# A change to a kernel

A Trainium2 kernel in Tile. Each change is traced through the code before it is run; then its result is given, and at the end why.

## The inputs

From the reference program:

~~~python
D_MODEL = 1024
BATCH = 1
SEQ = 1024
DEPTH = 1
A_HEADS = 4
A_HEAD_DIM = 64
A_WIDTH = A_HEADS * A_HEAD_DIM
IDX_HEADS = 4
IDX_DIM = 64
TOPK_MAX = 256
B_GROUPS = 4
B_WIDTH = 256
B_GROUP_DIM = B_WIDTH // B_GROUPS
CHUNK = 128
C_HEADS = 4
C_HEAD_DIM = 32
C_V_DIM = 2 * C_HEAD_DIM
C_WIDTH = C_HEADS * C_V_DIM
N_BRANCH = 3
D_FF = 4 * D_MODEL
Q_BLOCK = 128
EPS = 1e-6
NEG = -1e30
IN_SIZES = (
    A_WIDTH, A_WIDTH, A_WIDTH,
    IDX_HEADS * IDX_DIM, IDX_DIM, IDX_HEADS,
    2 * B_WIDTH,
    C_HEADS * 2 * C_HEAD_DIM,
    C_HEADS * 2 * C_HEAD_DIM,
    C_WIDTH,
    N_BRANCH * D_MODEL,
)
N_IN = sum(IN_SIZES)
kernel_name = "hybrid_dsa_gmlp_diffattn_gated"
_first_inputs = setup_inputs
_narrow_inputs = setup_inputs
~~~

The reference program's inputs, by name, type and shape:

~~~text
x: float32 [1, 1024, 1024]
attn_norm_g: float32 [1, 1024]
w_in: float32 [1, 1024, 5444]
idx_k_norm_g: float32 [1, 64]
idx_k_norm_b: float32 [1, 64]
sgu_norm_g: float32 [1, 256]
sgu_norm_b: float32 [1, 256]
sgu_w_s: float32 [1, 4, 128, 128]
sgu_b_s: float32 [1, 4, 128]
diff_lambda: float32 [1, 4, 32]
diff_subln_g: float32 [1, 64]
w_branch_a: float32 [1, 256, 1024]
w_branch_b: float32 [1, 256, 1024]
w_branch_c: float32 [1, 256, 1024]
w_out: float32 [1, 1024, 1024]
mlp_norm_g: float32 [1, 1024]
w_ff1: float32 [1, 1024, 4096]
w_ff2: float32 [1, 4096, 1024]
final_norm_g: float32 [1024]
~~~

## The kernel

This version passes the check below. Parts that the changes do not touch are left out, as marked.

~~~python
import math
from contextlib import ExitStack
import concourse.bass as bass
import concourse.tile as tile
from concourse import mybir
from concourse.masks import make_identity
# ... lines 7 to 12 stand in the diff
P = 128
S = 1024
D = 1024
NT = S // P
KC = D // P
# ... lines 18 to 25 left out
O_AQ, O_AK, O_AV, O_IQ, O_IK, O_B, O_CQ, O_CK, O_CV, O_G = (
    0, 256, 512, 768, 1024, 1092, 1604, 1860, 2116, 2372)
IKW = 68
def trunk_kernel(tc, x, attn_g, w_in, ikg, ikb, sgug, sgub, sguw, sgubs, dlam, dsub,
                 wba, wbb, wbc, w_out, mlp_g, w_ff1, w_ff2, fin_g, out):
    nc = tc.nc
    x, w_in, sguw, sgubs, dlam = x[0], w_in[0], sguw[0], sgubs[0], dlam[0]
    w_br = {"a": wba[0], "b": wbb[0], "c": wbc[0]}
    w_out, w_ff1, w_ff2, out = w_out[0], w_ff1[0], w_ff2[0], out[0]
    with ExitStack() as top:
        cst = top.enter_context(tc.tile_pool(name="cst", bufs=1, reuse_waits="tile"))
        bigctx = top.enter_context(ExitStack())
# ... lines 38 to 49 stand in the diff
            br, bh, bl = bufs
            shape = [P, kc, nb]
            sz = "%d" % (kc * nb)
            raw = pool.tile(shape, F32, name="wr", tag="wr" + sz, bufs=br)
            dma(raw, src[k0:k0 + kc * P, c0:c0 + nb].rearrange("(k p) n -> p k n", p=P))
            H = pool.tile(shape, F32R, name="wh", tag="wh" + sz, bufs=bh)
            L = pool.tile(shape, F32R, name="wl", tag="wl" + sz, bufs=bl)
            nc.scalar.copy(H, raw)
            nc.gpsimd.tensor_tensor(L, raw, hi(H), op=ALU.subtract)
            return H, L
        def mm(ps, pairs):
            n = len(pairs)
            for i, (st, mv) in enumerate(pairs):
                nc.tensor.matmul(ps, st, mv, start=(i == 0), stop=(i == n - 1))
        def split_pairs(chunks):
            pairs = []
# ... lines 66 to 72 stand in the diff
        nc.vector.memset(nhalf, -0.5)
        def rstd_of(ms, shape, name):
            r = small(shape, name)
            nc.gpsimd.tensor_tensor(r, ms, nhalf[:, 0:shape[1]], op=ALU.pow)
# ... lines 77 to 84 left out
        def to_T(hn, i, TH, TL, tpool):
            half, c = divmod(i, 4)
            for cg in range(2):
                tp = tpool.tile([P, 4, P], F32, name="tp", tag="tp")
                for k in range(4):
                    nc.tensor.transpose(tp[:, k, :], hn[:, (4 * cg + k) * P:(4 * cg + k + 1) * P], ident)
                dH = TH[half][:, 4 * cg:4 * cg + 4, c * P:(c + 1) * P]
                dL = TL[half][:, 4 * cg:4 * cg + 4, c * P:(c + 1) * P]
                nc.scalar.copy(dH, tp)
                nc.vector.tensor_tensor(dL, tp, hi(dH), op=ALU.subtract)
        def big_pair(name):
# ... lines 96 to 124 stand in the diff
                return load_slab(wp, w_in, 0, c0, 8, P, W1)
            xts = []
            g_bc = stk("g_bc", F32)
            for i in range(NT):
                xt = ebuf("xt") if i % 2 == 0 else ebuf("xt")
                dma(xt, x[i * P:(i + 1) * P, :])
# ... lines 131 to 177 stand in the diff
                nc.vector.bn_stats(st6, ikn[:, i, :])
                nc.vector.bn_aggr(mv[:, i, :], st6)
                store_v(ps, "c", i)
            cm = p1.tile([P, 2 * S], BF16, name="cm")
# ... lines 182 to 189 stand in the diff
            sb_bc = p1.tile([P, 256], F32, name="sb_bc")
            dma(sg_bc, sgug[0].partition_broadcast(P))
            dma(sb_bc, sgub[0].partition_broadcast(P))
            subg = p1.tile([P, 1], F32, name="subg")
# ... lines 194 to 202 stand in the diff
            for i in range(NT):
                nc.vector.tensor_scalar(ikn[:, i, :], ikn[:, i, :], mv[:, i, 0:1], ikrs[:, i:i + 1],
                                        op0=ALU.subtract, op1=ALU.mult)
            nc.vector.tensor_tensor(ikn, ikn, ikg_bc.unsqueeze(1).to_broadcast([P, NT, 64]), op=ALU.mult)
            nc.vector.tensor_tensor(ikn, ikn, ikb_bc.unsqueeze(1).to_broadcast([P, NT, 64]), op=ALU.add)
            KS1 = stk("iKH")
            KS2 = stk("iKL")
            for g in range(2):
                tp = pst.tile([P, 4, P], F32, name="tp", tag="tp")
# ... lines 212 to 218 left out
            def new_scr(name):
                return [[dram.tile([P, S], F32, name="%s%d%d" % (name, j, l)) for l in range(2)] for j in range(2)]
            def proj_T(c0, scr, lo0=0):
                for jt in range(2):
                    w_ = load_st(c0 + jt * P)
                    for half in range(2):
                        lo = lo0 if half == 0 else 0
# ... lines 226 to 233 stand in the diff
                        dma(scr[jt][0][:, cs], hi(H[:, 0:w]))
                        dma(scr[jt][1][:, cs], hi(L[:, 0:w]))
                        yield
# ... lines 237 to 247 left out
            def cmask(i, n):
                return cm[:, S - P * i:S - P * i + n]
            def index_head(h):
                j, r = divmod(h, 2)
                Q = stk("iQ")
                dma(hi(Q[0:64, 256:S]), iq_s[j][0][r * 64:(r + 1) * 64, 256:S])
# ... lines 254 to 267 stand in the diff
                index_head(h)
            pr = small([P, 2, 32], "lpr", 1)
            nc.vector.tensor_tensor(pr[:, 0, :], lq[:, 0, :], lq[:, 1, :], op=ALU.mult)
            nc.vector.tensor_tensor(pr[:, 1, :], lq[:, 2, :], lq[:, 3, :], op=ALU.mult)
# ... lines 272 to 277 left out
            M = {}
            NQ = len(QT)
            ON_ACT = (7, 4, 3)
            thr = p1.tile([P, NQ], F32, name="selthr")
            def to_float(K, tag):
                t = small([P, NQ], "selt", 2, I32)
                f = small([P, NQ], tag, 2, I32)
# ... lines 285 to 290 stand in the diff
                K = small([P, NQ], "selK", 1, I32)
                nc.vector.memset(K, INT_MIN)
                for b in range(31, -1, -1):
                    cand = small([P, NQ], "selc", 2, I32)
                    if b == 31:
                        nc.vector.memset(cand, 0)
                    else:
                        nc.vector.tensor_scalar(cand, K, 1 << b, None, op0=ALU.bitwise_or)
# ... lines 299 to 305 stand in the diff
                                                 accum_out=cnt[:, a:a + 1])
                        else:
                            nc.vector.tensor_scalar(junk[:, 0:P * (i + 1)], sc[i], th, None,
                                                    op0=ALU.is_lt, op1=ALU.add, accum_out=cnt[:, a:a + 1])
# ... lines 310 to 313 left out
                lo = small([P, NQ], "sello", 1, I32)
                hi_ = small([P, NQ], "selhi", 1, I32)
# ... lines 316 to 323 left out
                nc.vector.tensor_scalar(hi_, hi_, 16, None, op0=ALU.logical_shift_left)
                nc.vector.tensor_tensor(K1, hi_, lo, op=ALU.bitwise_or)
                f1 = to_float(K1, "self")
                cnt = small([P, NQ], "selcnt", 2)
# ... lines 328 to 334 stand in the diff
                nc.vector.tensor_scalar(ge, cnt, float(TOPK), None, op0=ALU.is_ge)
# ... lines 336 to 356 stand in the diff
            def pv_pair(Pt, j, V, finish):
                O = pso.tile([P, 256], F32, name="O", tag="O")
                last = 2 * j + 1
                for m_ in range(j + 1):
                    blocks = [(kt, q) for kt in (2 * m_, 2 * m_ + 1) for q in range(2) if kt <= 2 * j + q]
                    w = len(blocks) * P
                    tp = pst.tile([P, 4, P], F32, name="tp", tag="tp")
                    order = sorted(range(len(blocks)), key=lambda b: -blocks[b][1])
                    def tr(b):
                        kt, q = blocks[b]
                        return nc.tensor.transpose(tp[:, b, :], Pt[q][:, kt * P:(kt + 1) * P], ident)
                    first = tr(order[0])
                    with tc.issue_after(first.ins):
# ... lines 370 to 377 stand in the diff
                        a = 0 if kt == 2 * m_ else 256
                        q0 = P if kt == last else 0
# ... lines 380 to 399 stand in the diff
                for h in range(4):
                    Qs, Ks = [], []
                    for sub in range(2):
                        hs = 2 * h + sub
                        j, r = divmod(hs, 4)
                        Q, Kk = stk("cQ"), stk("cK")
# ... lines 406 to 412 left out
                    for j in range(4):
                        Pt, r1s = [], []
                        for q in range(2):
                            i = 2 * j + q
# ... lines 417 to 428 stand in the diff
                            cc = small([P, 1], "ccc")
                            nc.vector.reciprocal(r1, s1)
                            nc.vector.reciprocal(r2, s2_)
                            nc.vector.scalar_tensor_tensor(cc, s1, neglam, r2, op0=ALU.mult, op1=ALU.mult)
                            nc.vector.scalar_tensor_tensor(E1[:, 0:n], E2[:, 0:n], cc, E1[:, 0:n],
                                                           op0=ALU.mult, op1=ALU.add)
                            Pt.append(E1)
                            r1s.append(r1)
# ... lines 437 to 461 stand in the diff
                                                axis=mybir.AxisListType.X, op=ALU.add)
                        ms = small([P, 4], "oms")
# ... lines 464 to 510 stand in the diff
                    ve = small([P, 1], "veb")
                    nc.vector.bn_stats(st6, gv)
# ... lines 513 to 515 left out
                    nc.vector.tensor_scalar(gv, gv, mv_[:, 0:1], r, op0=ALU.subtract, op1=ALU.mult)
                    nc.gpsimd.tensor_tensor(gv, gv, sg_bc, op=ALU.mult)
# ... lines 518 to 529 stand in the diff
                        ps = mmps()
# ... lines 531 to 585 stand in the diff
                    rs = slice(r * 64, r * 64 + 64)
                    Q, K1, K2 = stk("aQ"), stk("aK1"), stk("aK2")
                    dma(hi(Q[0:64, :]), aq_s[jq][0][rs, :])
# ... lines 589 to 593 left out
                    dma(hi(V), vscr["a"][h].rearrange("p k e -> p (k e)"))
                    for j in range(4):
                        Pt = []
# ... lines 597 to 626 stand in the diff
                        return False
                return True
            def run_all(g):
                while next(g, 0) is None:
                    pass
            sel = selection()
# ... lines 633 to 639 stand in the diff
                more = next(ca, 0) is None
                next(sel, 0)
                next(fill, 0)
                k += 1
# ... lines 644 to 679 stand in the diff
                return psm.tile([P, 512], F32, name="mm2", tag="mm2")
            x3 = [p2.tile([P, D], F32, name="x3_%d" % i) for i in range(NT)]
            h2 = [p2.tile([P, 8, 512], F32R, name="h2H%d" % i) for i in range(2)]
# ... lines 683 to 687 left out
            def wo_pairs(i, slab, k0):
                half, c = divmod(i, 4)
# ... lines 690 to 717 left out
            fp = ph.enter_context(tc.tile_pool(name="fp", bufs=1, reuse_waits="tile", side="right"))
            FG = 4
            NG = D_FF // (FG * P)
            WF = (3, 5, 5)
# ... lines 722 to 760 left out
def kernel(**inputs):
# ... lines 762 to 768 left out
    for name in _INS:
        a = _np.ascontiguousarray(inputs[name])
        arrays[f"in_{name}_dram"] = a
        args.append(nc.dram_tensor(f"in_{name}_dram", a.shape, _mybir.dt.from_np(a.dtype), kind="ExternalInput").ap())
    for i, (shape, dtype) in enumerate(_OUTS):
        dt = _mybir.dt.from_np(_np.dtype(dtype))
        args.append(nc.dram_tensor(f"out_{i}_dram", shape, dt, kind="ExternalOutput").ap())
    with _tile.TileContext(nc) as tc:
        trunk_kernel(tc, *args)
    r = _run(nc, [arrays], core_ids=[0])
    return r.results[0]["out_0_dram"]
~~~

## The check

Each version is built for the chip and then run in the instruction-level simulator with its race detector on. The run must end, and the outputs must be finite and agree with the reference within bounds. A version can fail by a data race, a semaphore race, a deadlock, NaN or inf, wrong values, a read of memory that it has not written, or a refusal by the build. The simulator fills memory that was never written with NaN and refuses most reads of bytes that still belong to an earlier tile. Tile gives a tile its slot at its first write; tiles of one tag take their slots in the order in which the code first writes them, while other ready work may be reordered; a deadlock over slots is found when the kernel is built. The race detector takes semaphore waits and drains, with what follows from them, as order. Queue order serves between TensorE's matmuls and transposes, except in the row-tile case below; on another engine it does not order a compute instruction's write after an earlier compute instruction's read, whatever the distance. It also counts as data races, when nothing orders them, two engines on one PSUM bank and 32-partition quadrant, reads included; two matmuls from different row tiles of one tiling mode into one bank and quadrant; and two Pool instructions in which different Q7 cores both read or both write the same 16 partitions, the cores being counted from each operand's start partition. A wait on an engine's compute instruction covers its earlier compute instructions. Most reads of SBUF or PSUM bytes last written under another tensor's name are refused, padding included.

## Change 1, to the kernel above

~~~diff
--- before.py
+++ after.py
@@ -7,6 +7,7 @@
 F32 = mybir.dt.float32
 F32R = mybir.dt.float32r
 BF16 = mybir.dt.bfloat16
+F16 = mybir.dt.float16
 I32 = mybir.dt.int32
 AF = mybir.ActivationFunctionType
 ALU = mybir.AluOpType
@@ -38,12 +39,12 @@
         big = bigctx.enter_context(tc.tile_pool(name="big", bufs=4, reuse_waits="tile", side="right"))
         wpctx = bigctx.enter_context(ExitStack())
         wp = wpctx.enter_context(tc.tile_pool(name="wp", bufs=1, reuse_waits="tile", side="right"))
-        sm = top.enter_context(tc.tile_pool(name="sm", bufs=1, reuse_waits="tile"))
         dram = top.enter_context(tc.tile_pool(name="dram", bufs=1, space=bass.MemoryType.DRAM))
         def dma(dst, src):
             nc.sync.dma_start(dst, src)
+        spool = [None]
         def small(shape, name, bufs=4, dtype=F32):
-            return sm.tile(shape, dtype, name=name, tag=name, bufs=bufs)
+            return spool[0].tile(shape, dtype, name=name, tag=name, bufs=bufs)
         def hi(t):
             return t.bitcast(F32)
         def load_slab(pool, src, k0, c0, kc, nb, bufs):
@@ -66,7 +67,7 @@
             for sh, sl, mh, ml in chunks:
                 pairs += [(sh, mh), (sh, ml), (sl, mh)]
             return pairs
-        W1 = (2, 2, 2)
+        W1 = (2, 3, 3)
         ident = cst.tile([P, P], F32, name="ident")
         make_identity(nc, ident)
         nhalf = cst.tile([P, 8], F32, name="nhalf")
@@ -96,29 +97,42 @@
             Hs = [big.tile([P, 8, 512], F32R, name=name + "H", tag="big") for _ in range(2)]
             Ls = [big.tile([P, 8, 512], F32R, name=name + "L", tag="big") for _ in range(2)]
             return Hs, Ls
-        m_b = [dram.tile([P, S], F32, name="m_b%d" % j) for j in range(8)]
-        t_g = {z: [dram.tile([P, S], F32, name="t_%s%d" % (z, j)) for j in range(8)] for z in "ac"}
+        t_g = {z: [dram.tile([P, S], F32, name="t_%s%d" % (z, j)) for j in range(8)] for z in "abc"}
+        y_s = {z: [[dram.tile([P, S], F32, name="y_%s%d%d" % (z, l, c)) for c in range(2)] for l in range(2)]
+               for z in "abc"}
         hH, hL = big_pair("h")
         with ExitStack() as ph:
             p1 = ph.enter_context(tc.tile_pool(name="p1", bufs=1, reuse_waits="tile"))
+            spool[0] = p1
             psm = ph.enter_context(tc.tile_pool(name="psm", bufs=3, space=bass.MemoryType.PSUM))
-            pss = ph.enter_context(tc.tile_pool(name="pss", bufs=1, space=bass.MemoryType.PSUM))
+            pss = ph.enter_context(tc.tile_pool(name="pss", bufs=2, space=bass.MemoryType.PSUM))
             pst = ph.enter_context(tc.tile_pool(name="pst", bufs=2, space=bass.MemoryType.PSUM))
             pso = ph.enter_context(tc.tile_pool(name="pso", bufs=1, space=bass.MemoryType.PSUM))
             def stk(name, dtype=F32R):
                 return p1.tile([P, S], dtype, name=name, tag="stk", bufs=6)
-            NE = 3
+            NE = 4
             def ebuf(name, dtype=F32):
                 return p1.tile([P, S], dtype, name=name, tag="E", bufs=NE)
-            def s2(name, shape=(P, 512), dtype=F32):
-                return p1.tile(list(shape), dtype, name=name, tag="s2", bufs=8)
+            def eu(name, dtype=F32):
+                return p1.tile([P, 1088], dtype, name=name, tag="Eu", bufs=2)
+            def ring(tag, bufs, n, dt=F32):
+                def f(name, shape=(P, n), dtype=dt):
+                    return p1.tile(list(shape), dtype, name=name, tag=tag, bufs=bufs)
+                return f
+            st2 = ring("st", 4, 512)
+            g1 = ring("g", 4, 256)
+            pt = ring("pt", 4, 512, F32R)
+            oa = ring("oa", 7, 256)
+            sja = ring("sja", 1, S, BF16)
+            sjd = ring("sjd", 1, S, BF16)
+            sjp = ring("sjp", 1, S, F16)
             YW = 2176
             def ybuf(name, dtype=F32R):
-                return p1.tile([P, YW], dtype, name=name, tag="y", bufs=4)
-            def yT_tiles(name):
-                return [ybuf(name + s)[:, 0:2 * S].rearrange("p (c n) -> p c n", c=2) for s in ("H", "L")]
+                return p1.tile([P, YW], dtype, name=name, tag="y", bufs=2)
             def mmps():
                 return psm.tile([P, 512], F32, name="mm", tag="mm")
+            def spsum():
+                return pss.tile([P, 512], F32, name="S", tag="S")
             def load_cols(c0):
                 return [load_slab(wp, w_in, 512 * i, c0, 4, 256, W1) for i in range(2)]
             def load_st(c0):
@@ -131,47 +145,54 @@
                 xts.append(xt)
                 if i == 0:
                     dma(g_bc, attn_g[0].partition_broadcast(P))
-                    cvk = []
+                    cv_parts = []
+                    for alloc, k0, kn in ((ybuf, 0, 6), (eu, 6, 2)):
+                        pair = [alloc(nm, F32R)[:, 0:kn * 324].rearrange("p (k n) -> p k n", k=kn)
+                                for nm in ("cvH", "cvL")]
+                        cv_parts.append((k0, kn, pair))
                     for s in range(2):
-                        raw = wp.tile([P, 4, 256], F32, name="wr", tag="wr1024", bufs=2)
+                        raw = wp.tile([P, 4, 256], F32, name="wr", tag="wr1024", bufs=W1[0])
                         dma(raw, w_in[512 * s:512 * s + 512, O_CV:O_CV + 256].rearrange("(k p) n -> p k n", p=P))
-                        raw2 = s2("rik", (P, 4, IKW))
+                        raw2 = st2("rik", (P, 4, IKW))
                         dma(raw2, w_in[512 * s:512 * s + 512, O_IK:O_IK + IKW].rearrange("(k p) n -> p k n", p=P))
-                        H = ybuf("cvH")[:, 0:1296].rearrange("p (k n) -> p k n", k=4)
-                        L = ybuf("cvL")[:, 0:1296].rearrange("p (k n) -> p k n", k=4)
-                        for src, lo, hi_ in ((raw, 0, 256), (raw2, 256, 324)):
-                            nc.scalar.copy(H[:, :, lo:hi_], src)
-                            nc.gpsimd.tensor_tensor(L[:, :, lo:hi_], src, hi(H[:, :, lo:hi_]), op=ALU.subtract)
-                        cvk.append((H, L))
+                        for k0, kn, (H, L) in cv_parts:
+                            a, b = max(k0, 4 * s), min(k0 + kn, 4 * s + 4)
+                            if a >= b:
+                                continue
+                            for src, lo, hi_ in ((raw, 0, 256), (raw2, 256, 324)):
+                                sv = src[:, a - 4 * s:b - 4 * s, :]
+                                dH, dL = H[:, a - k0:b - k0, lo:hi_], L[:, a - k0:b - k0, lo:hi_]
+                                nc.scalar.copy(dH, sv)
+                                nc.gpsimd.tensor_tensor(dL, sv, hi(dH), op=ALU.subtract)
+                    cvk = {k: (H[:, k - k0, :], L[:, k - k0, :]) for k0, kn, (H, L) in cv_parts
+                           for k in range(k0, k0 + kn)}
                 junk = stk("junk", F32)
                 rms_apply(xt, g_bc, xt, junk)
                 to_T(xt, i, hH, hL, pst)
-            def tok_chunks(i, slabs, n0=0, n1=256):
+            def cols(slabs):
+                return {k: (slabs[k // 4][0][:, k % 4, :], slabs[k // 4][1][:, k % 4, :]) for k in range(KC)}
+            def tok_chunks(i, ws):
                 half, c = divmod(i, 4)
-                ch = []
-                for k in range(KC):
-                    H, L = slabs[k // 4]
-                    ch.append((hH[half][:, k, c * P:(c + 1) * P], hL[half][:, k, c * P:(c + 1) * P],
-                               H[:, k % 4, n0:n1], L[:, k % 4, n0:n1]))
-                return ch
+                cs = slice(c * P, (c + 1) * P)
+                return [(hH[half][:, k, cs], hL[half][:, k, cs]) + ws[k] for k in range(KC)]
             def tr_chunks(half, w, lo=0):
                 H, L = w
                 return [(H[:, k, :], L[:, k, :], hH[half][:, k, lo:512], hL[half][:, k, lo:512])
                         for k in range(KC)]
             vscr = {"c": dram.tile([4, P, 8, P], F32, name="cvs"), "a": dram.tile([4, P, 8, P], F32, name="avs")}
             def store_v(ps, key, i):
-                vt = s2("vt", (P, 4, 2, 64), F32R)
+                vt = st2("vt", (P, 4, 2, 64), F32R)
                 pv = ps[:, 0:256].rearrange("p (h e) -> p h e", h=4)
                 nc.scalar.copy(vt[:, :, 0, :], pv)
                 nc.vector.tensor_tensor(vt[:, :, 1, :], pv, hi(vt[:, :, 0, :]), op=ALU.subtract)
                 dma(vscr[key].rearrange("h p k e -> p h k e")[:, :, i, :],
                     hi(vt).rearrange("p h l e -> p h (l e)"))
-            ikn = s2("ikn", (P, NT, 64))
+            ikn = sja("ikn", (P, NT, 64), F32)
             wh_sc = p1.tile([P, NT, 4], F32, name="wh_sc")
             mv = p1.tile([P, NT, 2], F32, name="ikmv")
             for i in range(NT):
                 ps = mmps()
-                mm(ps[:, 0:324], split_pairs(tok_chunks(i, cvk, 0, 324)))
+                mm(ps[:, 0:324], split_pairs(tok_chunks(i, cvk)))
                 nc.vector.tensor_copy(ikn[:, i, :], ps[:, 256:320])
                 nc.vector.tensor_copy(wh_sc[:, i, :], ps[:, 320:324])
                 st6 = small([P, 6], "st6")
@@ -182,8 +203,8 @@
             nc.gpsimd.memset(cm, 0.0)
             nc.gpsimd.affine_select(out=cm, in_=cm, compare_op=ALU.is_ge, fill=NEG, base=S,
                                     pattern=[[-1, 2 * S]], channel_multiplier=1)
-            ikg_bc = p1.tile([P, 64], F32, name="ikg_bc")
-            ikb_bc = p1.tile([P, 64], F32, name="ikb_bc")
+            early = sjd("early", (P, 512), F32)
+            ikg_bc, ikb_bc = early[:, 0:64], early[:, 64:128]
             dma(ikg_bc, ikg[0].partition_broadcast(P))
             dma(ikb_bc, ikb[0].partition_broadcast(P))
             sg_bc = p1.tile([P, 256], F32, name="sg_bc")
@@ -194,9 +215,24 @@
             dma(subg[0:64, :], dsub[0].unsqueeze(1))
             dma(subg[64:128, :], dsub[0].unsqueeze(1))
             nc.vector.tensor_scalar(subg, subg, 1.0 - LAM_INIT, None, op0=ALU.mult)
-            lq = p1.tile([P, 4, 32], F32, name="lq")
-            dma(lq.rearrange("p a b -> p (a b)"), dlam.rearrange("a b -> (a b)").partition_broadcast(P))
+            lq = early[:, 128:256].rearrange("p (a b) -> p a b", a=4)
+            dma(early[:, 128:256], dlam.rearrange("a b -> (a b)").partition_broadcast(P))
             neglam = p1.tile([P, 1], F32, name="neglam")
+            wl = st2("wsl", (P, 4, P))
+            dma(wl, sguw.rearrange("g t s -> t g s"))
+            nc.gpsimd.affine_select(out=wl, in_=wl, compare_op=ALU.is_ge, fill=0.0, base=0,
+                                    pattern=[[0, 4], [-1, P]], channel_multiplier=1)
+            wT = p1.tile([P, 4, P], F32, name="wsT")
+            tp = pst.tile([P, 4, P], F32, name="tp", tag="tp")
+            for g in range(4):
+                nc.tensor.transpose(tp[:, g, :], wl[:, g, :], ident)
+            nc.scalar.copy(wT, tp)
+            bsl = small([4, P], "bsl", 1)
+            dma(bsl, sgubs)
+            bsT = p1.tile([P, 4], F32, name="bsT")
+            tp = pst.tile([P, 4, P], F32, name="tp", tag="tp")
+            nc.tensor.transpose(tp[:, 0, 0:4], bsl, ident[0:4, 0:4])
+            nc.scalar.copy(bsT, tp[:, 0, 0:4])
             ikr = small([P, NT], "ikr", 1)
             nc.vector.tensor_scalar(ikr, mv[:, :, 1], EPS, None, op0=ALU.add)
             ikrs = rstd_of(ikr, [P, NT], "ikrs")
@@ -226,8 +262,8 @@
                         w = 512 - lo
                         ps = mmps()
                         mm(ps[:, 0:w], split_pairs(tr_chunks(half, w_, lo)))
-                        H = s2("stH", (P, 512), F32R)
-                        L = s2("stL", (P, 512), F32R)
+                        H = st2("stH", (P, 512), F32R)
+                        L = st2("stL", (P, 512), F32R)
                         nc.scalar.copy(H[:, 0:w], ps[:, 0:w])
                         nc.vector.tensor_tensor(L[:, 0:w], ps[:, 0:w], hi(H[:, 0:w]), op=ALU.subtract)
                         cs = slice(half * 512 + lo, half * 512 + 512)
@@ -254,14 +290,13 @@
                 dma(hi(Q[64:128, 256:S]), iq_s[j][1][r * 64:(r + 1) * 64, 256:S])
                 for i in QT:
                     n = P * (i + 1)
-                    ps = pss.tile([P, S], F32, name="S", tag="S")
+                    r_ = ebuf("ir")
                     for a in range(0, n, 512):
                         b = min(n, a + 512)
-                        nc.tensor.matmul(ps[:, a:b], Q[:, i * P:(i + 1) * P], KS1[:, a:b], start=True, stop=False)
-                        nc.tensor.matmul(ps[:, a:b], Q[0:64, i * P:(i + 1) * P], KS2[0:64, a:b],
-                                         start=False, stop=True)
-                    r_ = ebuf("ir")
-                    nc.scalar.activation(r_[:, 0:n], ps[:, 0:n], AF.Relu, scale=0.0625)
+                        ps = spsum()[:, 0:b - a]
+                        nc.tensor.matmul(ps, Q[:, i * P:(i + 1) * P], KS1[:, a:b], start=True, stop=False)
+                        nc.tensor.matmul(ps, Q[0:64, i * P:(i + 1) * P], KS2[0:64, a:b], start=False, stop=True)
+                        nc.scalar.activation(r_[:, a:b], ps, AF.Relu, scale=0.0625)
                     nc.vector.scalar_tensor_tensor(sc[i], r_[:, 0:n], wh_sc[:, i, h:h + 1],
                                                    cmask(i, n) if h == 0 else sc[i], op0=ALU.mult, op1=ALU.add)
             for h in range(4):
@@ -285,6 +320,8 @@
                 nc.vector.tensor_scalar(t, K, 31, INT_MAX, op0=ALU.arith_shift_right, op1=ALU.bitwise_and)
                 nc.vector.tensor_tensor(f, K, t, op=ALU.bitwise_xor)
                 return f
+            def sjunk(i):
+                return (sja if i in ON_ACT else sjd)("junk")
             def selection():
                 for a, i in enumerate(QT):
                     nc.vector.memset(thr[:, a:a + 1], float(P * (i + 1) - TOPK * (2 if i in ON_ACT else 1)))
@@ -299,7 +336,7 @@
                     f = to_float(cand, "self")
                     cnt = small([P, NQ], "selcnt", 2)
                     for a, i in enumerate(QT):
-                        junk = s2("selj", (P, S), BF16)
+                        junk = sjunk(i)
                         th = f[:, a:a + 1].bitcast(F32)
                         if i in ON_ACT:
                             nc.scalar.activation(junk[:, 0:P * (i + 1)], sc[i], AF.Sign, bias=th, scale=-1.0,
@@ -328,7 +365,7 @@
                 nc.vector.memset(cnt, 0.0)
                 for a, i in enumerate(QT):
                     if i in ON_ACT:
-                        junk = s2("selj", (P, S), BF16)
+                        junk = sjunk(None)
                         nc.vector.tensor_scalar(junk[:, 0:P * (i + 1)], sc[i], f1[:, a:a + 1].bitcast(F32), None,
                                                 op0=ALU.is_ge, op1=ALU.add, accum_out=cnt[:, a:a + 1])
                 ge = small([P, NQ], "selge", 2, I32)
@@ -336,21 +373,25 @@
                 nc.vector.copy_predicated(K, ge, K1)
                 yield
                 tau = to_float(K, "tau")
+                ms_ = [eu("M%d" % k) for k in range(2)]
+                mplace = {6: (ms_[0], 0), 5: (ms_[0], 896), 3: (ms_[0], 1664),
+                          7: (ms_[1], 0), 4: (ms_[1], 1024), 2: (ms_[1], 1664)}
                 for a, i in enumerate(QT):
                     n = P * (i + 1)
                     th = tau[:, a:a + 1].bitcast(F32)
-                    gt = s2("selj", (P, S), BF16)[:, 0:n]
-                    eq = s2("seleq", (P, S), BF16)[:, 0:n]
+                    gt = sja("selgt")[:, 0:n]
+                    eq = sjd("seleq")[:, 0:n]
                     cg = small([P, 1], "selcg", 2)
                     need = small([P, 1], "selneed", 2)
                     nc.vector.tensor_scalar(gt, sc[i], th, None, op0=ALU.is_gt, op1=ALU.add, accum_out=cg)
                     nc.vector.tensor_scalar(eq, sc[i], th, None, op0=ALU.is_equal)
                     nc.vector.tensor_scalar(need, cg, -1.0, float(TOPK), op0=ALU.mult, op1=ALU.add)
-                    pf = ebuf("pf")[:, 0:n]
+                    pf = sjp("pf")[:, 0:n]
                     nc.vector.tensor_tensor_scan(pf, eq, cm[:, 0:n], 0.0, op0=ALU.add, op1=ALU.add)
                     nc.vector.scalar_tensor_tensor(eq, pf, need, eq, op0=ALU.is_le, op1=ALU.mult)
                     nc.vector.tensor_tensor(gt, gt, eq, op=ALU.add)
-                    m = p1.tile([P, n], BF16, name="M%d" % i)
+                    t_, o_ = mplace[i]
+                    m = t_.bitcast(BF16)[:, o_:o_ + n]
                     nc.vector.tensor_scalar(m, gt, -1.0, -NEG, op0=ALU.add, op1=ALU.mult)
                     M[i] = m
                     yield
@@ -370,8 +411,8 @@
                         for b in order[1:]:
                             tr(b)
                     tpf = tp.rearrange("p k n -> p (k n)")
-                    H = s2("ptH", (P, 512), F32R)
-                    L = s2("ptL", (P, 512), F32R)
+                    H = pt("ptH")
+                    L = pt("ptL")
                     nc.scalar.copy(H[:, 0:w], tpf[:, 0:w])
                     nc.vector.tensor_tensor(L[:, 0:w], tpf[:, 0:w], hi(H[:, 0:w]), op=ALU.subtract)
                     for kt in (2 * m_, 2 * m_ + 1):
@@ -380,20 +421,25 @@
                         for part, T in enumerate((H, L)):
                             nc.tensor.matmul(O[:, q0:256], V[:, kt * P:(kt + 1) * P], T[:, a:a + 256 - q0],
                                              start=(kt == 0 and part == 0), stop=(kt == last and part == 1))
-                lo = s2("olo", (64, 256))
+                lo = oa("olo", (64, 256))
                 nc.scalar.copy(lo, O[64:128, :])
                 finish(O, lo)
-            def softmax_tile(ps, n, mask, scale, name):
+            def softmax_tile(logits, n, mask, scale, name):
                 E = ebuf(name)
-                m = small([P, 1], name + "m", 6)
-                nc.vector.tensor_tensor_reduce(out=E[:, 0:n], in0=ps[:, 0:n], in1=mask, op0=ALU.add, op1=ALU.min,
-                                               scale=-scale, scalar=3e38, accum_out=m)
+                m = None
+                for a in range(0, n, 512):
+                    b = min(n, a + 512)
+                    mp = small([P, 1], name + "m", 6)
+                    nc.vector.tensor_tensor_reduce(out=E[:, a:b], in0=logits(a, b), in1=mask[:, a:b], op0=ALU.add,
+                                                   op1=ALU.min, scale=-scale, scalar=3e38, accum_out=mp)
+                    if m is not None:
+                        nc.vector.tensor_tensor(mp, mp, m, op=ALU.min)
+                    m = mp
                 s_ = small([P, 1], name + "s", 6)
                 nc.scalar.activation(E[:, 0:n], E[:, 0:n], AF.Exp, bias=m, scale=-1.0, accum_out=s_)
                 return E, s_
             cq_s, ck_s = new_scr("cq"), new_scr("ck")
             aq_s, ak_s = new_scr("aq"), new_scr("ak")
-            state = {}
             def c_attention():
                 o_s = [dram.tile([P, 4, 256], F32, name="o_s%d" % g) for g in range(2)]
                 scale = 32.0 ** -0.5
@@ -417,12 +463,12 @@
                             n = P * (i + 1)
                             es = []
                             for sub in range(2):
-                                ps = pss.tile([P, S], F32, name="S", tag="S")
-                                for a in range(0, n, 512):
-                                    b = min(n, a + 512)
-                                    nc.tensor.matmul(ps[:, a:b], Qs[sub][:, i * P:(i + 1) * P], Ks[sub][:, a:b],
+                                def logits(a, b, sub=sub, i=i):
+                                    ps = spsum()[:, 0:b - a]
+                                    nc.tensor.matmul(ps, Qs[sub][:, i * P:(i + 1) * P], Ks[sub][:, a:b],
                                                      start=True, stop=True)
-                                es.append(softmax_tile(ps, n, cmask(i, n), scale, "cE"))
+                                    return ps
+                                es.append(softmax_tile(logits, n, cmask(i, n), scale, "cE"))
                             (E1, s1), (E2, s2_) = es
                             r1 = small([P, 1], "cr1", 6)
                             r2 = small([P, 1], "cr2")
@@ -437,25 +483,23 @@
                             if q == 0:
                                 yield
                         def finish(O, lo, j=j, h=h, r1s=r1s):
-                            oT = s2("oT", (64, 256))
+                            oT = oa("oT", (64, 256))
                             nc.vector.tensor_tensor(oT, O[0:64, :], lo, op=ALU.add)
                             tp = pst.tile([P, 4, P], F32, name="tp", tag="tp")
                             for q in range(2):
                                 nc.tensor.transpose(tp[:, q, 0:64], oT[:, q * P:(q + 1) * P], ident[0:64, 0:64])
-                            ot = s2("ot", (P, 2, 64))
+                            ot = oa("ot", (P, 2, 64))
                             for q in range(2):
                                 nc.scalar.activation(ot[:, q, :], tp[:, q, 0:64], AF.Copy, scale=r1s[q])
                             dma(o_s[j // 2][:, 2 * (j % 2):2 * (j % 2) + 2, h * 64:(h + 1) * 64], ot)
                         pv_pair(Pt, j, V, finish)
                         yield
-                yc = yT_tiles("yc")
-                state["c"] = yc
                 for g in range(2):
                     tps = [pst.tile([P, 4, P], F32, name="tp", tag="tp") for _ in range(2)]
                     og = ebuf("og").rearrange("p (i c) -> p i c", i=4)
                     dma(og, o_s[g])
                     for k in range(4):
-                        sq = s2("osq", (P, 256))
+                        sq = oa("osq")
                         ss = small([P, 4], "oss")
                         nc.vector.tensor_tensor(sq, og[:, k, :], og[:, k, :], op=ALU.mult)
                         nc.vector.tensor_reduce(ss, sq.rearrange("p (h e) -> p h e", h=4),
@@ -464,47 +508,33 @@
                         nc.vector.tensor_scalar(ms, ss, 1.0 / 64, EPS, op0=ALU.mult, op1=ALU.add)
                         r = rstd_of(ms, [P, 4], "orstd")
                         ov = og[:, k, :].rearrange("p (h e) -> p h e", h=4)
-                        on = s2("on", (P, 4, 64))
+                        on = oa("on", (P, 4, 64))
                         nc.vector.tensor_tensor(on, ov, r.unsqueeze(2).to_broadcast([P, 4, 64]), op=ALU.mult)
                         onf = on.rearrange("p h e -> p (h e)")
                         for c in range(2):
                             nc.tensor.transpose(tps[c][:, k, :], onf[:, c * P:(c + 1) * P], ident)
                     for c in range(2):
                         tpf = tps[c].rearrange("p k n -> p (k n)")
-                        dH = yc[0][:, c, g * 512:(g + 1) * 512]
-                        dL = yc[1][:, c, g * 512:(g + 1) * 512]
+                        dH, dL = pt("ycH"), pt("ycL")
                         nc.scalar.activation(dH, tpf, AF.Copy, scale=subg)
                         nc.vector.scalar_tensor_tensor(dL, tpf, subg, hi(dH), op0=ALU.mult, op1=ALU.subtract)
+                        for l, d_ in enumerate((dH, dL)):
+                            dma(y_s["c"][l][c][:, g * 512:(g + 1) * 512], hi(d_))
                     yield
             def sgu():
-                wl = s2("wsl", (P, 4, P))
-                dma(wl, sguw.rearrange("g t s -> t g s"))
-                nc.gpsimd.affine_select(out=wl, in_=wl, compare_op=ALU.is_ge, fill=0.0, base=0,
-                                        pattern=[[0, 4], [-1, P]], channel_multiplier=1)
-                wT = s2("wsT", (P, 4, P))
-                tp = pst.tile([P, 4, P], F32, name="tp", tag="tp")
-                for g in range(4):
-                    nc.tensor.transpose(tp[:, g, :], wl[:, g, :], ident)
-                nc.scalar.copy(wT, tp)
-                bsl = small([4, P], "bsl", 1)
-                dma(bsl, sgubs)
-                bsT = p1.tile([P, 4], F32, name="bsT")
-                tp = pst.tile([P, 4, P], F32, name="tp", tag="tp")
-                nc.tensor.transpose(tp[:, 0, 0:4], bsl, ident[0:4, 0:4])
-                nc.scalar.copy(bsT, tp[:, 0, 0:4])
                 def gelu2(ps, dst):
-                    sq = s2("gsq", (P, 256))
+                    sq = g1("gsq")
                     nc.scalar.activation(sq, ps, AF.Square)
                     nc.vector.tensor_scalar(sq, sq, 0.044715, 1.0, op0=ALU.mult, op1=ALU.add)
                     nc.vector.tensor_tensor(sq, sq, ps, op=ALU.mult)
                     nc.scalar.activation(sq, sq, AF.Tanh, scale=GELU_C)
                     nc.vector.scalar_tensor_tensor(dst, sq, 1.0, ps, op0=ALU.add, op1=ALU.mult)
-                vs = load_cols(O_B + 256)
+                vs = cols(load_cols(O_B + 256))
                 vn_s = [dram.tile([P, 4, 256], F32, name="vn_s%d" % g) for g in range(2)]
                 for i in range(NT):
                     ps = mmps()
                     mm(ps[:, 0:256], split_pairs(tok_chunks(i, vs)))
-                    gv = s2("gv", (P, 256))
+                    gv = g1("gv")
                     gelu2(ps[:, 0:256], gv)
                     st6 = small([P, 6], "st6")
                     mv_ = small([P, 2], "mvb")
@@ -518,12 +548,10 @@
                     nc.gpsimd.tensor_tensor(gv, gv, sb_bc, op=ALU.add)
                     dma(vn_s[i // 4][:, i % 4, :], gv)
                     yield
-                us = load_cols(O_B)
-                yb = yT_tiles("yb")
-                state["b"] = yb
+                us = cols(load_cols(O_B))
                 for g2 in range(2):
-                    u = p1.tile([P, S], F32, name="u", tag="Eu", bufs=2).rearrange("p (i c) -> p i c", i=4)
-                    vn = p1.tile([P, S], F32, name="vn", tag="Eu", bufs=2).rearrange("p (i c) -> p i c", i=4)
+                    u = eu("u")[:, 0:S].rearrange("p (i c) -> p i c", i=4)
+                    vn = eu("vn")[:, 0:S].rearrange("p (i c) -> p i c", i=4)
                     dma(vn, vn_s[g2])
                     for k in range(4):
                         i = 4 * g2 + k
@@ -531,55 +559,41 @@
                         mm(ps[:, 0:256], split_pairs(tok_chunks(i, us)))
                         gelu2(ps[:, 0:256], u[:, k, :])
                         yield
+                    yield
                     for g in range(4):
-                        pv = pso.tile([P, 256], F32, name="O", tag="O").rearrange("p (i e) -> p i e", i=4)
-                        nc.tensor.matmul(pv, wT[:, g, :], vn[:, :, g * 64:(g + 1) * 64],
-                                         start=True, stop=True)
+                        pv = mmps()[:, 0:256].rearrange("p (i e) -> p i e", i=4)
+                        nc.tensor.matmul(pv, wT[:, g, :], vn[:, :, g * 64:(g + 1) * 64], start=True, stop=True)
                         uv = u[:, :, g * 64:(g + 1) * 64]
                         nc.vector.scalar_tensor_tensor(uv, pv, bsT[:, g:g + 1], uv, op0=ALU.add, op1=ALU.mult)
+                    yield
                     for c in range(2):
-                        for k2 in range(2):
-                            tp = pso.tile([P, 256], F32, name="O", tag="O")
-                            for k in range(2):
-                                nc.tensor.transpose(tp[:, k * P:(k + 1) * P],
-                                                    u[:, 2 * k2 + k, c * P:(c + 1) * P], ident)
-                            t0 = g2 * 512 + k2 * 256
-                            dH = yb[0][:, c, t0:t0 + 256]
-                            dL = yb[1][:, c, t0:t0 + 256]
-                            nc.scalar.activation(dH, tp, AF.Copy, scale=0.5)
-                            nc.vector.scalar_tensor_tensor(dL, tp, 0.5, hi(dH), op0=ALU.mult, op1=ALU.subtract)
+                        tp = mmps()
+                        for k in range(4):
+                            nc.tensor.transpose(tp[:, k * P:(k + 1) * P], u[:, k, c * P:(c + 1) * P], ident)
+                        yt = [st2("yt", (P, 512), F32R) for _ in range(2)]
+                        nc.scalar.activation(yt[0], tp, AF.Copy, scale=0.5)
+                        nc.vector.scalar_tensor_tensor(yt[1], tp, 0.5, hi(yt[0]), op0=ALU.mult, op1=ALU.subtract)
+                        for l in range(2):
+                            dma(y_s["b"][l][c][:, g2 * 512:(g2 + 1) * 512], hi(yt[l]))
                     yield
             def proj_v(c0, key):
-                slabs = load_cols(c0)
+                slabs = cols(load_cols(c0))
                 for i in range(NT):
                     ps = mmps()
                     mm(ps[:, 0:256], split_pairs(tok_chunks(i, slabs)))
                     store_v(ps, key, i)
                     yield
-            def br_pairs(w, z, half):
-                hs = slice(half * 512, half * 512 + 512)
-                (bH, bL), (yH, yL) = w, state[z]
-                return split_pairs([(bH[:, k, :], bL[:, k, :], yH[:, k, hs], yL[:, k, hs]) for k in range(2)])
-            def load_br(z, j):
-                return load_slab(wp, w_br[z], 0, j * P, 2, P, (1, 2, 2))
             def gates(z, zi):
                 for j in range(8):
                     w_ = load_st(O_G + zi * D + j * P)
-                    bw = load_br(z, j) if z == "b" else None
                     for half in range(2):
                         ps = mmps()
                         mm(ps, split_pairs(tr_chunks(half, w_)))
-                        t = s2("gt")
+                        t = st2("gt")
                         nc.scalar.activation(t, ps, AF.Tanh, scale=0.5)
-                        if z == "b":
-                            pb = mmps()
-                            mm(pb, br_pairs(bw, z, half))
-                            nc.vector.scalar_tensor_tensor(t, t, 1.0, pb, op0=ALU.add, op1=ALU.mult)
-                        dma((m_b if z == "b" else t_g[z])[j][:, half * 512:half * 512 + 512], t)
+                        dma(t_g[z][j][:, half * 512:half * 512 + 512], t)
                         yield
             def a_attention():
-                ya = yT_tiles("ya")
-                state["a"] = ya
                 scale = 64.0 ** -0.5
                 for h in range(4):
                     jq, r = divmod(h, 2)
@@ -597,30 +611,38 @@
                         for q in range(2):
                             i = 2 * j + q
                             n = P * (i + 1)
-                            ps = pss.tile([P, S], F32, name="S", tag="S")
-                            for a in range(0, n, 512):
-                                b = min(n, a + 512)
-                                nc.tensor.matmul(ps[:, a:b], Q[:, i * P:(i + 1) * P], K1[:, a:b],
-                                                 start=True, stop=False)
-                                nc.tensor.matmul(ps[:, a:b], Q[0:64, i * P:(i + 1) * P], K2[0:64, a:b],
+                            def logits(a, b, i=i):
+                                ps = spsum()[:, 0:b - a]
+                                nc.tensor.matmul(ps, Q[:, i * P:(i + 1) * P], K1[:, a:b], start=True, stop=False)
+                                nc.tensor.matmul(ps, Q[0:64, i * P:(i + 1) * P], K2[0:64, a:b],
                                                  start=False, stop=True)
-                            E, s_ = softmax_tile(ps, n, M[i] if i in M else cmask(i, n), scale, "aE")
+                                return ps
+                            E, s_ = softmax_tile(logits, n, M[i] if i in M else cmask(i, n), scale, "aE")
                             rr = small([P, 1], "arr")
                             nc.vector.reciprocal(rr, s_)
                             nc.gpsimd.tensor_scalar(E[:, 0:n], E[:, 0:n], rr, 1.0, op0=ALU.mult, op1=ALU.mult)
                             Pt.append(E)
                         def finish(O, lo, j=j, rs=rs, jq=jq):
-                            yf = s2("yf", (P, 256))
-                            nc.vector.tensor_tensor(yf[rs, :], O[0:64, :], lo, op=ALU.add)
-                            dH = ya[0][rs, jq, j * 256:(j + 1) * 256]
-                            dL = ya[1][rs, jq, j * 256:(j + 1) * 256]
-                            nc.scalar.copy(dH, yf[rs, :])
-                            nc.vector.tensor_tensor(dL, yf[rs, :], hi(dH), op=ALU.subtract)
+                            yf = oa("yf", (64, 256))
+                            yt = [oa("yt", (64, 256), F32R) for _ in range(2)]
+                            nc.vector.tensor_tensor(yf, O[0:64, :], lo, op=ALU.add)
+                            nc.scalar.copy(yt[0], yf)
+                            nc.vector.tensor_tensor(yt[1], yf, hi(yt[0]), op=ALU.subtract)
+                            for l in range(2):
+                                dma(y_s["a"][l][jq][rs, j * 256:(j + 1) * 256], hi(yt[l]))
                         pv_pair(Pt, j, V, finish)
                         yield
             def chain(*gens):
                 for g in gens:
                     yield from g
+            def zipped(*gens):
+                gens = list(gens)
+                while gens:
+                    for g in list(gens):
+                        if next(g, 0) == 0:
+                            gens.remove(g)
+                        else:
+                            yield
             def step(g, n=1):
                 for _ in range(n):
                     if next(g, 0) == 0:
@@ -633,7 +655,8 @@
             for g in (proj_T(O_CQ, cq_s), proj_T(O_CK, ck_s)):
                 for _ in g:
                     step(sel)
-            fill = chain(proj_T(O_AQ, aq_s), proj_T(O_AK, ak_s), proj_v(O_AV, "a"), sgu(), gates("b", 1))
+            fill = chain(zipped(sgu(), chain(proj_T(O_AQ, aq_s), proj_T(O_AK, ak_s), gates("c", 2))),
+                         proj_v(O_AV, "a"), gates("b", 1), gates("a", 0))
             ca = c_attention()
             more, k = True, 0
             while more:
@@ -644,36 +667,54 @@
                 if k % 2:
                     next(fill, 0)
             run_all(sel)
-            run_all(fill)
-            fill = chain(gates("c", 2), gates("a", 0))
             aa = a_attention()
             while next(aa, 0) is None:
                 next(fill, 0)
                 next(fill, 0)
             run_all(fill)
+            yT = {}
+            for z in "bca":
+                if z == "b":
+                    b2 = [ybuf("ybH"), ybuf("ybL")]
+                    tiles = [[t[:, c * S:(c + 1) * S] for c in range(2)] for t in b2]
+                elif z == "c":
+                    tiles = [[stk("ycT") for c in range(2)] for l in range(2)]
+                else:
+                    tiles = [[stk("yaT") for c in range(2)], [ebuf("yaT", F32R) for c in range(2)]]
+                for l in range(2):
+                    for c in range(2):
+                        dma(hi(tiles[l][c]), y_s[z][l][c])
+                yT[z] = tiles
             mH, mL = big_pair("m")
             for j in range(8):
-                wa, wc = load_br("a", j), load_br("c", j)
-                ta, t_c, mb = stk("ta", F32), stk("tc", F32), stk("mb", F32)
-                dma(ta, t_g["a"][j])
-                dma(t_c, t_g["c"][j])
-                dma(mb, m_b[j])
+                bw = {}
+                for z in "bca":
+                    raw, bH, bL = g1("wr", (P, 2, P)), oa("wh", (P, 2, P), F32R), oa("wl", (P, 2, P), F32R)
+                    dma(raw, w_br[z][:, j * P:(j + 1) * P].rearrange("(k p) n -> p k n", p=P))
+                    nc.scalar.copy(bH, raw)
+                    nc.gpsimd.tensor_tensor(bL, raw, hi(bH), op=ALU.subtract)
+                    bw[z] = bH, bL
                 for half in range(2):
                     hs = slice(half * 512, half * 512 + 512)
-                    pc, pa = mmps(), mmps()
-                    mm(pc, br_pairs(wc, "c", half))
-                    mm(pa, br_pairs(wa, "a", half))
-                    c_, a_ = t_c[:, hs], ta[:, hs]
-                    nc.vector.scalar_tensor_tensor(c_, c_, 1.0, pc, op0=ALU.add, op1=ALU.mult)
-                    nc.gpsimd.tensor_tensor(c_, c_, mb[:, hs], op=ALU.add)
-                    nc.vector.scalar_tensor_tensor(a_, a_, 1.0, pa, op0=ALU.add, op1=ALU.mult)
-                    nc.gpsimd.tensor_tensor(a_, a_, c_, op=ALU.add)
+                    acc = None
+                    for z in "bca":
+                        (bH, bL), (yH, yL) = bw[z], yT[z]
+                        t = (st2("tg") if z != "c" else pt("tg", dtype=F32))
+                        dma(t, t_g[z][j][:, hs])
+                        ps = mmps()
+                        mm(ps, split_pairs([(bH[:, k, :], bL[:, k, :], yH[k][:, hs], yL[k][:, hs])
+                                            for k in range(2)]))
+                        nc.vector.scalar_tensor_tensor(t, t, 1.0, ps, op0=ALU.add, op1=ALU.mult)
+                        if acc is not None:
+                            nc.gpsimd.tensor_tensor(t, t, acc, op=ALU.add)
+                        acc = t
                     dH = mH[half][:, j, :]
-                    nc.scalar.activation(dH, a_, AF.Copy, scale=0.5)
-                    nc.vector.scalar_tensor_tensor(mL[half][:, j, :], a_, 0.5, hi(dH),
+                    nc.scalar.activation(dH, acc, AF.Copy, scale=0.5)
+                    nc.vector.scalar_tensor_tensor(mL[half][:, j, :], acc, 0.5, hi(dH),
                                                    op0=ALU.mult, op1=ALU.subtract)
         with ExitStack() as ph:
             p2 = ph.enter_context(tc.tile_pool(name="p2", bufs=1, reuse_waits="tile"))
+            spool[0] = p2
             psm = ph.enter_context(tc.tile_pool(name="psm2", bufs=6, space=bass.MemoryType.PSUM))
             pst = ph.enter_context(tc.tile_pool(name="pst2", bufs=2, space=bass.MemoryType.PSUM))
             def mmps():
~~~

### Trace

1. The hunks, in order.
- `F16` is added.
- The `sm` pool goes; `small` draws from `spool[0]` (p1, later p2).
- `W1` becomes (2, 3, 3).
- `m_b` goes; `t_g` covers "abc", and `y_s` DRAM tiles are new.
- pss has 2 one-bank tiles; `NE` is 4; `s2` splits into rings `st`, `g`, `pt`, `oa`, `sja`, `sjd`, `sjp`; `eu` is 1088 wide; `y` has 2 slots.
- The `cv` weights are split between `y` (k 0-5) and `Eu` (k 6-7).
- `ikn` moves to `sja`; `ikg`, `ikb`, `lq` share `early` in `sjd`; the SGU constants are made early.
- `index_head` and `softmax_tile` work per 512-column chunk.
- Masks M live in two `Eu` tiles; `pf` is fp16.
- Branch outputs go through `y_s`.
- `sgu` uses `mmps` and gains yields.
- `fill` becomes one chain with `zipped`, and `run_all(fill)` before `a_attention` is removed.
- The merge loop is rewritten.

2. PSUM. The pools are psm 3, pss 2, pst 2, pso 1, which is 8 banks. `spsum()[:, 0:b - a]` is at most 512 fp32, 2 KiB, one bank as the Trainium skill requires of a matmul output. For i=7, n=1024, chunks 0-512 and 512-1024 take one tile each. It fits.

3. Split weights. For s=0, part (0,6) has a=0, b=4, and part (6,2) has a=6, b=4 and is skipped. For s=1, part (0,6) has a=4, b=6 with source rows 0:2 into H[:, 4:6], and part (6,2) has a=6, b=8 with source rows 2:4 into H[:, 0:2]. Every k of 0..7 is written before `cvk` is read. Widths 6*324=1944 and 2*324=648 fit 2176 and 1088.

4. Is the chunked maximum right? `mp` holds the minimum of -scale*(x+mask) per chunk, then `tensor_tensor(mp, mp, m, op=ALU.min)` merges them. Exp uses bias=m, scale=-1. The value equals that of the whole-row form, and six slots cover the two tiles used per row. Closed.

5. M layout. `bitcast(BF16)` makes 2176 columns. Tile 0 holds 0-896, 896-1664, 1664-2176; tile 1 holds 0-1024, 1024-1664, 1664-2048. Nothing overlaps. Counts in `pf` reach at most 1024, which fp16 holds exactly.

6. Can `Eu` deadlock between M and `u`/`vn`? `sgu` yields 8, then 4+1+1+1 per g2, 22 in all. In `zipped` its step m is fill step 2m-1 while both run. The second `u`/`vn` come at sgu step 16, fill step 31, reached at k=21. `sel` has had 8 steps before the loop. With one yield per bit (its line is among those left out), M starts at its step 34, k=26, after that pair. M then waits for sgu's end, and sgu needs no `sja`, `sjd` or `sjp` slot. No cycle shows.

7. `wh1024`, 3 slots. `vs` takes two and one `load_st` takes the third. `us` comes at fill step 17, after the last reads of `vs` at step 15. At most three are live at once, so this closes.

8. Space. Replaced tags were E 12288, Eu 8192, s2 16384, y 34816, M 8448, small constants 1024, wp 29696: 110848 bytes. New ones are E 16384, Eu 8704, st 8192, g 4096, pt 8192, oa 7168, the sj tags 6144, y 17408, wT 2048, wp 32768: 111104. Growth is 256 bytes per partition. The full total cannot be formed, as the `sc` tiles are left out.

9. The removed `run_all(fill)`. Everything `a_attention` reads from DRAM must already be traced by the fill steps of the c loop: `aq_s`, `ak_s` and `vscr["a"]`. Is it? The loop body runs `next(ca, 0)`, `next(sel, 0)`, `next(fill, 0)`, `k += 1`, `if k % 2: next(fill, 0)`.
- `c_attention` yields, in its printed lines, 4 heads x 4 j x 2 = 32, plus 2 for the g loop: 34. The loop therefore has 35 trips, the last one still running its fill.
- Fill steps: trip 1 makes 2 (k=1 is odd), trip 2 makes 1, and so on. Over 35 trips that is 35 + 18 = 53.

10. What do 53 steps cover?
- The `sgu` side of `zipped` yields 22, per step 6.
- The other side yields 4 (AQ) + 4 (AK) + 16 (`gates("c", 2)`, 8 j x 2 halves) = 24.
- `zipped` yields once per successful `next`, 46 in all. A generator's end makes no yield, so step 47 falls through to `proj_v(O_AV, "a")` and does i=0.
- Step 53 does i=6. The i=7 store would be step 54.

11. Next in the code are `run_all(sel)` and `aa = a_attention()`, whose first `next(aa, 0)` precedes any further fill step. For h=0 it issues `dma(hi(V), vscr["a"][h].rearrange("p k e -> p (k e)"))`, all eight k slices of the head. `store_v` has written `[:, :, i, :]` for i = 0..6 only. Slice k=7, 128 columns on all 128 partitions, has never been written.

12. Could Tile order the i=7 store before that load? Dependencies follow traced accesses. The store is traced after the load, so it is a write after a read and lands later. Nothing else writes `vscr["a"]`. The later heads are loaded after step 54 and are whole; only h=0 is short. Its V block kt=7 enters the j=3 product, so NaN would also follow if the load were let through.

13. Could left-out lines change the count? Lines 406-412 finish the Q and K loads and load V; a yield there would add trips. None is printed, and the parallel load block in `a_attention` goes straight on to its V load, though part of it too is left out. `aq_s` and `ak_s` end by fill step 16, so only V is exposed.

14. Remaining places. In the merge loop, six of seven `oa` slots are live per j, `st2` and `pt` hold the `tg` tiles, and six `stk`, two `y` and two `E` slots hold yT. `y_s` a, b and c are fully written by `run_all(fill)` and the attention loops before their loads. `early` is last read for lambda before selection's first `junk`. No fault there.

15. Forecast. The deciding fault is the off-by-one in interleaving: 53 fill steps against the 54 needed before head 0's V load. It does not depend on the schedule, since the trace order fixes it. It is met in the simulator as a read of DRAM bytes never written, before any NaN reaches an output. The doubts are an unseen yield in `c_attention` and the space total.

Verdict before the run: it reads memory that it has not written, or goes out of bounds (chance of passing: 17 in 100).

### Result

The version produced NaN or inf.

~~~text
NonfiniteError: avs_347 has 16384 nan elements, 12.5%
~~~

## Trying a fix

Steps 9 to 11 found it: `avs` is the name of `vscr["a"]`. One head holds 128 x 8 x 128 = 131072 elements; 16384 of them, 12.5%, are slice k=7. A repair must trace the i=7 store before head 0's V load; one `next(fill, 0)` before `a_attention` starts keeps the interleaving.

~~~diff
--- before.py
+++ after.py
@@ -668,4 +668,5 @@
                     next(fill, 0)
             run_all(sel)
+            next(fill, 0)
             aa = a_attention()
             while next(aa, 0) is None:
~~~

Step 54 now traces the i=7 `store_v` before head 0's load, so that load waits for all eight slices. No tile or byte is added, and the later fill steps move forward by one only. The message's single missing slice confirms the count of 53. What remains is a second fault behind this one, in `a_attention` or the rewritten merge loop, where the failed run may never have arrived. Chance of passing: 77 in 100.

The patched version passed the check.

The pass confirms the count: one more `next(fill, 0)` traces the last missing store in time, and no second fault showed. The patch cures the fault and keeps the interleaving of the change, with the later fill steps traced one step earlier. It rests on a count, though: one yield fewer in `c_attention`, or one more in `fill` ahead of the i=7 store, would leave slice k=7 unwritten again. The printed lines show no other place to mend. The patched version was not run on a chip.

## Why change 1 failed

The rule comes from the code and the message: the source of a load from a DRAM tile must be written by instructions traced earlier, since a store traced after the load is ordered behind it.

In the earlier passing kernel the load was safe twice over. `proj_v(O_AV, "a")` stood third in `fill`, so its stores were traced by fill step 16, and `run_all(fill)` drained whatever was left before `a_attention`. The change put 46 steps ahead of `proj_v` and also removed the drain; the fault needs both. A chip would be harmed too: by the code, head 0 reads whatever those HBM bytes hold (not run).

The trace in hindsight. The forecast named the right fault and the right place; steps 9 to 11 decided it, and their counts hold. One sentence of step 9 asks too much: not everything that `a_attention` reads must be traced in the c loop, only what it loads before its first yield. The later heads load after further fill steps, as step 12 says. The verdict's class was an unwritten read, while the run reported the same bytes as NaN. The result settles step 13's doubt: the count fits no extra yield in the left-out part of `c_attention`. The doubts over slots and space, in steps 6 and 8, rested on left-out lines; the pass of the patched version, which adds no tile, settles both.

To carry over. When a change removes a drain such as `run_all(fill)`, or moves a producer later in a chain of interleaved generators, count the yields on each side up to the first load that needs their stores. One step short leaves an unwritten slice.
